# Regrouped RG-LRU gate blocks with a hand-laid PSUM bank table and a reordered mix schedule on SP, ACT, DVE and PE

A Trainium2 kernel in raw Bass, reviewed for correctness before it was run.

## The reference

~~~python
import jax, jax.numpy as jnp
from jax import lax
import numpy as np
D_MODEL = 1024
BATCH = 1
SEQ = 512
DEPTH = 2
CHUNK = 64
LEFT_CHUNKS = 8
BAND = LEFT_CHUNKS + 1
N_HEADS = 16
HEAD_DIM = D_MODEL // N_HEADS
D_ATT = N_HEADS * HEAD_DIM
REL_CLIP = 128
N_REL = 2 * REL_CLIP + 1
D_RNN = ((4 * D_MODEL // 3 + 127) // 128) * 128
RNN_BLOCKS = 16
RNN_BLOCK_DIM = D_RNN // RNN_BLOCKS
CONV_WIDTH = 4
LRU_C = 8.0
D_FF = ((8 * D_MODEL // 3 + 127) // 128) * 128
EPS = 1e-6
IN_SPLITS = (D_RNN, 2 * D_RNN, 2 * D_RNN + D_ATT, 2 * D_RNN + 2 * D_ATT,
             2 * D_RNN + 3 * D_ATT, 2 * D_RNN + 3 * D_ATT + D_MODEL)
D_IN = 2 * D_RNN + 3 * D_ATT + 2 * D_MODEL
kernel_name = "hybrid_rglru_chunkattn_macaron"
def rms_norm(x, g):
    xf = x.astype(jnp.float32)
    ms = jnp.mean(xf * xf, axis=-1, keepdims=True)
    return (xf * lax.rsqrt(ms + EPS) * g.astype(jnp.float32)).astype(x.dtype)
def swiglu(h, w_gate, w_up, w_down):
    return (jax.nn.silu(h @ w_gate) * (h @ w_up)) @ w_down
def causal_depthwise_conv(x, w, b):
    S = x.shape[1]
    xp = jnp.pad(x, ((0, 0), (CONV_WIDTH - 1, 0), (0, 0)))
    out = b
    for j in range(CONV_WIDTH):
        out = out + xp[:, j:j + S] * w[j]
    return out
def block_diag_linear(x, w, b):
    B, S, _ = x.shape
    xb = x.reshape(B, S, RNN_BLOCKS, RNN_BLOCK_DIM)
    return jnp.einsum('bshi,hij->bshj', xb, w).reshape(B, S, D_RNN) + b
def rg_lru(x, w_a, b_a, w_x, b_x, lam):
    r = jax.nn.sigmoid(block_diag_linear(x, w_a, b_a).astype(jnp.float32))
    i = jax.nn.sigmoid(block_diag_linear(x, w_x, b_x).astype(jnp.float32))
    log_a = -LRU_C * r * jax.nn.softplus(-lam.astype(jnp.float32))
    a = jnp.exp(log_a)
    inp = jnp.sqrt(-jnp.expm1(2.0 * log_a)) * (i * x.astype(jnp.float32))
    def combine(left, right):
        a_l, b_l = left
        a_r, b_r = right
        return a_l * a_r, a_r * b_l + b_r
    _, h = lax.associative_scan(combine, (a, inp), axis=1)
    return h.astype(x.dtype)
def rel_bias_index():
    q_pos = np.arange(CHUNK)[:, None]
    k_pos = np.arange(BAND * CHUNK)[None, :] - LEFT_CHUNKS * CHUNK
    return np.clip(q_pos - k_pos, -REL_CLIP, REL_CLIP) + REL_CLIP
def chunked_attention(q, k, v, rel_table):
    B, S, H, Dh = q.shape
    N = S // CHUNK
    qc = q.reshape(B, N, CHUNK, H, Dh)
    pad = ((0, 0), (LEFT_CHUNKS, 0), (0, 0), (0, 0), (0, 0))
    kp = jnp.pad(k.reshape(B, N, CHUNK, H, Dh), pad)
    vp = jnp.pad(v.reshape(B, N, CHUNK, H, Dh), pad)
    band_idx = np.arange(N)[:, None] + np.arange(BAND)[None, :]
    kb = kp[:, band_idx].reshape(B, N, BAND * CHUNK, H, Dh)
    vb = vp[:, band_idx].reshape(B, N, BAND * CHUNK, H, Dh)
    valid = np.repeat(band_idx >= LEFT_CHUNKS, CHUNK, axis=1)
    bias = rel_table.astype(jnp.float32)[:, rel_bias_index()]
    s = jnp.einsum('bnqhd,bnkhd->bhnqk', qc, kb).astype(jnp.float32) * (HEAD_DIM ** -0.5)
    s = s + bias[None, :, None]
    s = jnp.where(valid[None, None, :, None, :], s, -1e30)
    p = jax.nn.softmax(s, axis=-1).astype(v.dtype)
    o = jnp.einsum('bhnqk,bnkhd->bnqhd', p, vb)
    return o.reshape(B, S, H * Dh)
def setup_inputs(seed: int = 0) -> dict:
    key = jax.random.key(seed)
    ks = jax.random.split(key, 32)
    nrm = lambda k, shape, scale: jax.random.normal(k, shape, jnp.float32) * scale
    gain = lambda k, shape: 1.0 + 0.02 * jax.random.normal(k, shape, jnp.float32)
    u = jax.random.uniform(ks[9], (DEPTH, D_RNN), jnp.float32, minval=0.9, maxval=0.999)
    a0 = u ** (1.0 / LRU_C)
    return {
        "x": nrm(ks[0], (BATCH, SEQ, D_MODEL), 1.0),
        "norm_ffn1": gain(ks[1], (DEPTH, D_MODEL)),
        "ffn1_w_gate": nrm(ks[2], (DEPTH, D_MODEL, D_FF), D_MODEL ** -0.5),
        "ffn1_w_up": nrm(ks[3], (DEPTH, D_MODEL, D_FF), D_MODEL ** -0.5),
        "ffn1_w_down": nrm(ks[4], (DEPTH, D_FF, D_MODEL), D_FF ** -0.5),
        "norm_mix": gain(ks[5], (DEPTH, D_MODEL)),
        "w_in": nrm(ks[6], (DEPTH, D_MODEL, D_IN), D_MODEL ** -0.5),
        "gate_bias": nrm(ks[7], (DEPTH, 2 * D_MODEL), 0.01),
        "conv_w": nrm(ks[8], (DEPTH, CONV_WIDTH, D_RNN), CONV_WIDTH ** -0.5),
        "conv_b": nrm(ks[10], (DEPTH, D_RNN), 0.01),
        "rg_w_a": nrm(ks[11], (DEPTH, RNN_BLOCKS, RNN_BLOCK_DIM, RNN_BLOCK_DIM), RNN_BLOCK_DIM ** -0.5),
        "rg_b_a": nrm(ks[12], (DEPTH, D_RNN), 0.01),
        "rg_w_x": nrm(ks[13], (DEPTH, RNN_BLOCKS, RNN_BLOCK_DIM, RNN_BLOCK_DIM), RNN_BLOCK_DIM ** -0.5),
        "rg_b_x": nrm(ks[14], (DEPTH, D_RNN), 0.01),
        "rg_lambda": jnp.log(a0) - jnp.log1p(-a0),
        "w_up_a": nrm(ks[15], (DEPTH, D_RNN, D_MODEL), D_RNN ** -0.5),
        "q_gain": gain(ks[16], (DEPTH, HEAD_DIM)),
        "k_gain": gain(ks[17], (DEPTH, HEAD_DIM)),
        "rel_table": nrm(ks[18], (DEPTH, N_HEADS, N_REL), 0.1),
        "w_up_b": nrm(ks[19], (DEPTH, D_ATT, D_MODEL), D_ATT ** -0.5),
        "w_out": nrm(ks[20], (DEPTH, D_MODEL, D_MODEL), D_MODEL ** -0.5),
        "norm_ffn2": gain(ks[21], (DEPTH, D_MODEL)),
        "ffn2_w_gate": nrm(ks[22], (DEPTH, D_MODEL, D_FF), D_MODEL ** -0.5),
        "ffn2_w_up": nrm(ks[23], (DEPTH, D_MODEL, D_FF), D_MODEL ** -0.5),
        "ffn2_w_down": nrm(ks[24], (DEPTH, D_FF, D_MODEL), D_FF ** -0.5),
    }
def reference(x, norm_ffn1, ffn1_w_gate, ffn1_w_up, ffn1_w_down, norm_mix, w_in, gate_bias,
              conv_w, conv_b, rg_w_a, rg_b_a, rg_w_x, rg_b_x, rg_lambda, w_up_a,
              q_gain, k_gain, rel_table, w_up_b, w_out,
              norm_ffn2, ffn2_w_gate, ffn2_w_up, ffn2_w_down):
    B, S, _ = x.shape
    for l in range(DEPTH):
        x = x + 0.5 * swiglu(rms_norm(x, norm_ffn1[l]), ffn1_w_gate[l], ffn1_w_up[l], ffn1_w_down[l])
        h = rms_norm(x, norm_mix[l])
        proj = h @ w_in[l]
        xr, yr, q, k, v, g_a, g_b = jnp.split(proj, IN_SPLITS, axis=-1)
        hr = rg_lru(causal_depthwise_conv(xr, conv_w[l], conv_b[l]),
                    rg_w_a[l], rg_b_a[l], rg_w_x[l], rg_b_x[l], rg_lambda[l])
        y_a = (jax.nn.gelu(yr) * hr) @ w_up_a[l]
        qh = rms_norm(q.reshape(B, S, N_HEADS, HEAD_DIM), q_gain[l])
        kh = rms_norm(k.reshape(B, S, N_HEADS, HEAD_DIM), k_gain[l])
        vh = v.reshape(B, S, N_HEADS, HEAD_DIM)
        y_b = chunked_attention(qh, kh, vh, rel_table[l]) @ w_up_b[l]
        gates = jnp.concatenate([g_a, g_b], axis=-1) + gate_bias[l]
        gate_a = jax.nn.sigmoid(gates[..., :D_MODEL])
        gate_b = jax.nn.sigmoid(gates[..., D_MODEL:])
        x = x + (gate_a * y_a + gate_b * y_b) @ w_out[l]
        x = x + 0.5 * swiglu(rms_norm(x, norm_ffn2[l]), ffn2_w_gate[l], ffn2_w_up[l], ffn2_w_down[l])
    return x
_drawn_inputs = setup_inputs
def setup_inputs(seed=0):
    import zlib
    import numpy as np
    out = dict(_drawn_inputs(seed))
    spreads = {}
    factors = {'norm_ffn1': 4.392,
     'norm_mix': 5.79,
     'gate_bias': 8.0,
     'rg_b_a': 23.293,
     'rg_b_x': 8.0,
     'q_gain': 8.0,
     'k_gain': 8.0,
     'rel_table': 7.362,
     'norm_ffn2': 4.984,
     'conv_b': 3.129}
    for name, (base, spread) in spreads.items():
        noise = np.random.default_rng([zlib.crc32(name.encode()), seed]).standard_normal(out[name].shape)
        drawn = base * np.exp(spread * noise) if base else spread * noise
        out[name] = __import__('jax').numpy.asarray(drawn.astype(out[name].dtype))
    for name, factor in factors.items():
        out[name] = (out[name] * factor).astype(out[name].dtype)
    return out
~~~

## The kernel before

This version passed the check below.

Parts that the change does not touch are left out, as marked.

~~~python
from contextlib import ExitStack
import numpy as np
import concourse.bass as bass
from concourse import mybir
F32, F32R = mybir.dt.float32, mybir.dt.float32r
ACT, ALU = mybir.ActivationFunctionType, mybir.AluOpType
P = 128
D, S, DEPTH = 1024, 512, 2
HEADS, HD, CHUNK = 16, 64, 64
REL_CLIP, CONV, LRU_C, EPS = 128, 4, 8.0, 1e-6
RNN = ((4 * D // 3 + P - 1) // P) * P
RB = RNN // 16
FF = ((8 * D // 3 + P - 1) // P) * P
KD, KR, KF, KS = D // P, RNN // P, FF // P, S // P
PAIR = 2 * P
TURNS = FF // PAIR
SLOTS, AHEAD = 4, 3
IDLE_TURNS = (16, 4)
CW = 4 * PAIR
XR0, YR0, Q0 = 0, RNN, 2 * RNN
K0, V0, G0 = Q0 + D, Q0 + 2 * D, Q0 + 3 * D
NB = RNN // RB
REST, MAIN = P - RB, KR
GROUPS = [[0, 1], [2, 3, 11], [4, 5, 12], [6, 7, 13], [8, 9, 10, 14, 15]]
GATED = [b for group in GROUPS for b in group]
HELD = 4
ORDER = np.concatenate([np.r_[t * RB:(t + 1) * RB, MAIN * RB + t * REST:MAIN * RB + (t + 1) * REST] for t in range(KR)])
def pieces(b):
    first, last = (b - MAIN) * RB, (b - MAIN + 1) * RB
    return [(t, RB + max(first - t * REST, 0), RB + min(last - t * REST, REST), max(t * REST - first, 0))
            for t in range(first // REST, (last - 1) // REST + 1)]
def rest_of(t):
    return [b for b in range(MAIN, NB) if any(p[0] == t for p in pieces(b))]
def moved(l, b, step):
    turn = (b - MAIN) % step
    return 16 * (sum(len(pieces(n)) for n in range(MAIN + turn, b + 1, step))
                 + l * sum(len(pieces(n)) for n in range(MAIN + turn, NB, step)))
def gates_through(l, b):
    return l * 2 * NB + 2 * (GATED.index(b) + 1)
G8 = [(0, 4), (4, 8)]
G22 = [(0, 4), (4, 8), (8, 12), (12, 16), (16, 20), (20, 22)]
G11A = [(0, 4), (4, 8), (8, 11)]
G11B = [(0, 3), (3, 6), (6, 9), (9, 11)]
UP_A = [G11A, G11A, G11B, G11B]
XR_CHUNKS = (KR // 2) * len(G8) + 1
FFN_CHUNKS = TURNS * 4 + (KD // 2) * len(G22)
MIX_CHUNKS = 2 * XR_CHUNKS + len(GROUPS) + sum(map(len, UP_A)) + 2 * KD + 2 * KD + KD + KD + KD
CHUNKS = 2 * FFN_CHUNKS + MIX_CHUNKS
BEFORE_ATTENTION = FFN_CHUNKS + MIX_CHUNKS - 3 * KD
PAR, NPAR = {}, 0
for _name, _n in (("ffn1_next", KD), ("mix", KD), ("ffn2", KD), ("gate", 2 * KD), ("conv_w", CONV * KR),
                  ("conv_b", KR), ("b_a", NB), ("b_x", NB), ("lam", KR), ("q_gain", 1), ("k_gain", 1)):
    PAR[_name] = NPAR
    NPAR += _n
RELW = 2 * REL_CLIP + 1
RELPAD = 3 * P - 1
RELROW = 5 * P
SCRATCH = 2048
LINE = 512
SMALL_END = 190
TURNED = [(0, KS * P, (0,)), (KS * P, KS * P, (1, 3)), (2 * KS * P, 2 * P, (2,))]
LATE, EARLY = (2, 3), (1, 0)
ENDS = [(0, KD // 2), (KD // 2, KD - 2), (KD - 2, KD - 1), (KD - 1, KD)]
BANDS_HELD = 3
HALF_LN2 = 0.5 * float(np.log(2.0))
TINY = 1e-37
PER_TURN = {"hi_made": 4, "lo_made": 4, "chunk_begun": 4, "for_dve": 4, "silu_made": 2, "to_split": 2,
# ... lines 68 to 77 left out
class Counts:
# ... lines 79 to 92 left out
    def next(self, sem, by=1):
        self.step(sem, by)
        return self.now(sem)
    def enter(self, kind, table, reg, first=0):
        self.open[kind] = (table, first, {n: c.n for n, c in self.all.items()})
        for n, c in self.all.items():
            c.loops[kind] = (reg, table.get(n, 0))
            c.n -= first * table.get(n, 0)
    def leave(self, kind, passes):
        table, first, before = self.open.pop(kind)
        for n, c in self.all.items():
# ... lines 104 to 108 left out
def trunk(nc, x_in, w_gate1, w_up1, w_down1, w_in, rg_band, w_up_a, w_up_b, w_out, w_gate2, w_up2, w_down2,
          params, rel_rev, first_gain, out):
    rel_rows = nc.dram_tensor("rel_rows", (DEPTH * HEADS, RELROW), F32)
    rel_band = nc.dram_tensor("rel_band", (DEPTH * HEADS, P, S), F32)
    ctx = ExitStack()
    with ctx:
        def sb(name, shape, dt=F32):
            return ctx.enter_context(nc.sbuf_tensor(name, shape, dt))
        def views(*parts):
            made = []
            with ExitStack() as scope:
                for n, (name, shape, dt) in enumerate(parts):
                    made.append(scope.enter_context(nc.sbuf_tensor(name, shape, dt)))
            return made
        def sem(name):
            return ctx.enter_context(nc.semaphore(name))
# ... lines 125 to 146 left out
        R = KR * S
# ... lines 148 to 158 left out
        TRI, N = P * (KS * (KS + 1) // 2), KD * S
# ... lines 160 to 172 left out
        ps = ctx.enter_context(nc.psum_tensor("ps", [P, 8, S], F32))
# ... lines 174 to 198 left out
        counted = {
            "hi_made": hi_made, "lo_made": lo_made, "chunk_begun": chunk_begun, "for_act": for_act,
            "silu_made": silu_made, "for_dve": for_dve, "square_made": square_made, "square_used": square_used, "square_split": square_split, "norm_hi": norm_hi, "norm_split": norm_split,
             "u_split": u_split, "gate_made": gate_made,
            "rstd_made": rstd_made,
# ... lines 204 to 216 left out
        x_loaded = [sem(f"x_loaded{n}") for n in range(2 * KS)]
        rel_loaded, rel_padded, rel_stored, consts_made = (
            sem("rel_loaded"), sem("rel_padded"), sem("rel_stored"), sem("consts_made"))
        out_made, out_stored = [sem(f"out_made{h}") for h in range(2)], sem("out_stored")
        end_turned = [sem(f"end_turned{h}") for h in range(2)]
        def end_block(n, c):
            if c == 0:
                return ps[:, n * KS // 2:(n + 1) * KS // 2, :]
            a, b = ENDS[c]
            return ps[:, 2 * (c - 1) + n, 0:KS // 2 * (b - a) * P].rearrange("p (t w) -> p t w", t=KS // 2)
        STARTS = {"lo_made": SLOTS}
        def counts(**starts):
            return Counts(counted, {**STARTS, **starts})
        def mix_bank(n):
            return 2 + n % 6
        def in_turn(*order):
            bank, n = {}, 2
            for kind, first, last in order:
                for t in range(first, last):
                    bank[kind, t] = mix_bank(n)
                    n += 1
            return bank
        BANK = in_turn(("xr", 0, 6), ("gate", 0, 4), ("xr", 6, 8), ("gate", 4, 10), ("xr", 8, 10), ("gate", 10, 16),
                       ("xr", 10, 11), ("gate", 16, 22), ("yr", 0, 2), ("gate", 22, 32), ("yr", 2, KR), ("g", 0, KD),
                       ("ua", 0, KD), ("qk", 0, 2 * KD))
        V_BANKS = [4, 5, 2, 3, 6, 4, 5, 7]
        UB_T, OUT_T = 0, KD
        TURN_BANK, OUT_BANK, GB_BANK = ((4, 5), (1, 3), (4, 5)), 6, 7
        def score_at(t, e, i):
            b = {3: 2 * e + 1, 2: 2 * e, 1: TURN_BANK[2][e] if t else 2 * e + 1, 0: 2 * e}[i]
            at = 3 * P if i == 0 and t else 0
            return b, slice(at, at + (i + 1) * P)
        block = ctx.enter_context(nc.Block())
        @block.sync
        def _(sp):
            C = counts(lo_made=0)
            place = [0]
            def load(src, shape, held=P):
                s = place[0] % SLOTS
                place[0] += 1
# ... lines 257 to 260 left out
            def rows(w, kt):
                return w.rearrange("l (k p) n -> p (l k) n", p=P)
            def pairs(w, kt, l, col, n_pairs, groups):
                v_ = rows(w, kt)
# ... lines 265 to 267 left out
            def ffn(w_gate, w_up, w_down, l, behind_first=None):
                g_, u_ = rows(w_gate, KD), rows(w_up, KD)
                if behind_first:
                    for w in (g_, u_):
                        for a, b in G8:
                            load(w[:, bass.ds(l * KD + a, 4), 0:PAIR], (4, PAIR))
                            if w is g_ and a == 0:
# ... lines 275 to 282 left out
                pairs(w_down, KF, l, 0, KD // 2, G22)
            def u_moves(l, b):
                slot = (b - MAIN) % HELD
                sp.wait_ge(u_split, l * KR + pieces(b)[-1][0] + 1)
                if b - MAIN >= HELD:
                    sp.wait_ge(for_act, KD + gates_through(l, b - HELD))
                for t, first, last, to in pieces(b):
                    sp.dma_start(block_u[slot][to:to + last - first, :, :].bitcast(F32),
                                 u_parts[first:last, :, t, :].bitcast(F32)).then_inc(u_moved[slot], 16)
            def gates_move(l, b):
                sp.wait_ge(gate_made, gates_through(l, b))
                for t, first, last, to in pieces(b):
                    sp.dma_start(i_and_r[first:last, :, t, :],
                                 block_gates[(b - MAIN) % 2][to:to + last - first, :, :]
                                 ).then_inc(gates_moved[(b - MAIN) % 2], 16)
            def x_in_tiles():
# ... lines 299 to 303 left out
            for l in range(DEPTH):
# ... lines 305 to 311 left out
                bands = rg_band.rearrange("l p n -> p l n")
                def gate_weights(n):
                    first = 2 * RB * sum(len(group) for group in GROUPS[:n])
                    last = first + 2 * RB * len(GROUPS[n])
                    load(bands[:, bass.ds(l, 1), first:last], (1, last - first), RB)
                def half_pair(base, j, g):
                    a, b = G8[g]
                    load(win[:, bass.ds(l * KD + a, b - a), base + j * PAIR:base + (j + 1) * PAIR], (b - a, PAIR))
                def last_tile(base):
                    load(win[:, bass.ds(l * KD, KD), base + (KR - 1) * P:base + KR * P], (KD, P))
                pairs(w_in, KD, l, XR0, 3, G8)
                gate_weights(0)
                pairs(w_in, KD, l, XR0 + 3 * PAIR, 1, G8)
                gate_weights(1)
                pairs(w_in, KD, l, XR0 + 4 * PAIR, 1, G8)
                gate_weights(2)
                last_tile(XR0)
                u_moves(l, 11)
                gate_weights(3)
                half_pair(YR0, 0, 0)
                u_moves(l, 12)
                half_pair(YR0, 0, 1)
                gates_move(l, 11)
                gate_weights(4)
                u_moves(l, 13)
                half_pair(YR0, 1, 0)
                half_pair(YR0, 1, 1)
                gates_move(l, 12)
                half_pair(YR0, 2, 0)
                u_moves(l, 14)
                half_pair(YR0, 2, 1)
                gates_move(l, 13)
                half_pair(YR0, 3, 0)
                u_moves(l, 15)
                half_pair(YR0, 3, 1)
                half_pair(YR0, 4, 0)
                gates_move(l, 14)
                gates_move(l, 15)
                half_pair(YR0, 4, 1)
                last_tile(YR0)
                pairs(w_in, KD, l, G0, KD // 2, G8)
                pairs(w_up_a, KR, l, 0, KD // 2, UP_A)
                pairs(w_in, KD, l, Q0, KD, G8)
                sp.wait_ge(band_masked, C.next(band_masked))
                sp.wait_ge(rel_stored, 32)
                def band_of(head):
                    n = head % BANDS_HELD
                    rows_ = rel_band[:, :, :].rearrange("h p n -> p h n")[:, bass.ds(l * HEADS + head, 1), :]
                    for p_, w_ in ((0, S - CHUNK), (CHUNK, S)):
                        sp.dma_start(bias_of[n][p_:p_ + CHUNK, 0:w_].rearrange("p (a n) -> p a n", a=1),
                                     rows_[p_:p_ + CHUNK, :, 0:w_]).then_inc(band_loaded[n], 16)
                for head in range(BANDS_HELD):
                    band_of(head)
# ... lines 365 to 393 left out
        def _(pool):
            C = counts()
# ... lines 396 to 419 left out
        def _(act):
            C = counts()
# ... lines 422 to 429 left out
            def col(name, j=0):
                return par[:, PAR[name] + j:PAR[name] + j + 1]
            def hi_of(dst, src):
                act.wait_ge(to_split, C.next(to_split))
                nc.scalar.activation(dst, src, ACT.Copy).then_inc(split_hi, C.made(split_hi))
# ... lines 435 to 451 left out
            def high(t, src, gain):
                nc.scalar.activation(h_hi[:, t, :], src, ACT.Identity, scale=gain).then_inc(split_hi, C.made(split_hi))
            def renewed(t, b, gain):
                C.step(bank_read[b])
                act.wait_ge(bank_read[b], C.now(bank_read[b]))
                high(t, x[:, t, :], gain)
                squared(t, x[:, t, :])
            def ffn(gains, ends=False, first=None, behind=None, ahead=2):
                sum_high()
                ring(ahead)
# ... lines 462 to 517 left out
            for l in range(DEPTH):
# ... lines 519 to 532 left out
                def conv_hi(t):
                    C.step(bank_read[BANK["xr", t]])
                    act.wait_ge(bank_read[BANK["xr", t]], C.now(bank_read[BANK["xr", t]]))
                    nc.scalar.activation(u_hi[:, t, :], u[:, t, :], ACT.Copy).then_inc(split_hi, C.made(split_hi))
                def gates(*blocks):
                    for b in blocks:
                        n = b - MAIN
                        if n >= 0 and (l or n >= 2):
                            act.wait_ge(gates_moved[n % 2], moved(l, b, 2) - 16 * len(pieces(b)))
                        for g in range(2):
# ... lines 543 to 547 left out
                            nc.scalar.activation(dst, ps[0:RB, BANK["gate", 2 * GATED.index(b) + g], :],
                                                 ACT.Sigmoid, bias=col("b_x" if g else "b_a", b)[0:RB, :]
                                                 ).then_inc(gate_made, C.made(gate_made))
                def decayed(first, last):
                    for m in range(first, last):
                        act.wait_ge(gated, C.next(gated))
                        nc.scalar.activation(scan[:, m, :], r[:, m, :], ACT.Tanh, scale=decay[:, 0, m:m + 1]
# ... lines 555 to 567 left out
                conv_init(3)
                ring()
                conv_hi(2)
                conv_hi(3)
                ring()
                conv_init(4)
                conv_init(5)
                ring()
                gates(0, 1)
                conv_hi(4)
                conv_hi(5)
                ring(2)
                act.wait_ge(decay_made, C.next(decay_made))
                conv_init(6)
                conv_init(7)
                ring()
                gates(2, 3, 11)
                conv_hi(6)
                conv_hi(7)
                ring(2)
                conv_init(8)
                conv_init(9)
                ring()
                gates(4, 5, 12)
                conv_hi(8)
                conv_hi(9)
                ring(2)
                conv_init(10)
                gates(6, 7)
                conv_hi(10)
                gates(13)
                ring()
                decayed(0, 2)
                ring()
                decayed(2, 4)
                ring()
                gates(8, 9, 10, 14, 15)
                ring()
                decayed(4, KR)
                act.preload_act_table_set("natural_log_exp_and_others")
                act.wait_ge(tanh_made, C.now(tanh_made))
                for m in range(KR + 2):
                    if m >= 2:
                        act.wait_ge(diff_made, C.next(diff_made))
                        nc.scalar.activation(scan[:, m - 2, :], scan[:, m - 2, :], ACT.Exp, scale=0.5, bias=HALF_LN2
                                             ).then_inc(drive_made, C.made(drive_made))
                    if m < KR:
                        nc.scalar.activation(gate[:, m % 2, :], scan[:, m, :], ACT.Ln, bias=1.0)
                        nc.scalar.activation(scan[:, m, :], scan[:, m, :], ACT.Ln, bias=TINY
                                             ).then_inc(logs_made, C.made(logs_made))
                        nc.scalar.activation(r[:, m, :], r[:, m, :], ACT.Exp, scale=decay[:, 1, m:m + 1])
                    if m % 2 and m <= KR:
                        ring()
                ring()
                for t in range(KR + 2):
                    if t < KR:
                        b = BANK["yr", t]
                        C.step(bank_read[b])
                        act.wait_ge(bank_read[b], C.now(bank_read[b]))
                        nc.scalar.activation(y[:, t, :], y[:, t, :], ACT.Gelu_apprx_tanh
                                             ).then_inc(gelu_made, C.made(gelu_made))
                    if t == KR:
                        act.preload_act_table_set("sigmoid_and_others")
                    if t >= 2:
                        hi_of(ya_hi[:, t - 2, :], tmp[:, t % 2, :])
                    if t in (1, 3, 5, 7, 9, 11):
                        ring()
                for t in range(KD):
                    if t % 2 == 0 and t:
                        ring()
                    b = BANK["g", t]
                    C.step(bank_read[b])
                    act.wait_ge(bank_read[b], C.now(bank_read[b]))
                    nc.scalar.activation(ya_out[:, t, :], ya_out[:, t, :], ACT.Sigmoid, bias=col("gate", t)
                                         ).then_inc(ga_act, C.made(ga_act))
                for j in range(KD // 2):
                    ring(len(UP_A[j]))
                for t in range(KD):
                    C.step(bank_read[BANK["ua", t]])
                act.preload_act_table_set("natural_log_exp_and_others")
                def head_rstd(t, ahead):
                    if t >= 2:
                        act.wait_ge(qk_made, C.next(qk_made))
                    summed(ahead)
                    nc.scalar.activation(gate[:, t % 2, :], ps[:, t % 2, :], ACT.Ln, scale=1.0 / HD, bias=EPS
                                         ).then_inc(bank_read[t % 2], C.made(bank_read[t % 2]))
                    act.wait_ge(bank_read[t % 2], C.now(bank_read[t % 2]))
                    nc.scalar.activation(gate[:, t % 2, :], gate[:, t % 2, :], ACT.Exp, scale=-0.5
                                         ).then_inc(qk_rstd, C.made(qk_rstd))
                for t in range(0, 2 * KD, 2):
                    ring(2)
                    for n in (t, t + 1):
                        b = BANK["qk", n]
                        part = qk[n // KD][:, n % KD, :]
                        C.step(bank_read[b])
                        act.wait_ge(bank_read[b], C.now(bank_read[b]))
# ... lines 664 to 728 left out
        def _(dve):
            C = counts(square_used=2)
# ... lines 731 to 757 left out
            def renewed(t, gain):
# ... lines 759 to 762 left out
                summed(t)
            def ffn(gain, ends=False, behind=None):
                with dve.Fori(0, TURNS) as i:
                    C.enter("turn", PER_TURN, i)
                    for m in range(2):
                        dve.wait_ge(for_dve, C.next(for_dve))
                        nc.vector.tensor_tensor(gate[:, m, :], ps[:, m, :], rstd, ALU.mult
                                                ).then_inc(bank_read[m], C.made(bank_read[m]))
                    for m in range(2):
                        dve.wait_ge(split_lo, C.now(split_lo, 1 - m))
                        dve.wait_ge(for_dve, C.next(for_dve))
                        nc.vector.tensor_tensor(tmp[:, m, :], ps[:, 2 + m, :], rstd, ALU.mult
                                                ).then_inc(bank_read[2 + m], C.made(bank_read[2 + m]))
# ... lines 776 to 787 left out
                for t in range(KD):
                    dve.wait_ge(for_dve, C.next(for_dve))
                    nc.vector.scalar_tensor_tensor(x[:, t, :], ps[:, 4 + t % 4, :], 0.5, x[:, t, :], ALU.mult, ALU.add
                                                   ).then_inc(bank_read[4 + t % 4], C.made(bank_read[4 + t % 4]))
# ... lines 792 to 821 left out
            for l in range(DEPTH):
# ... lines 823 to 862 left out
                def xr_out(b):
                    dve.wait_ge(for_dve, C.next(for_dve))
                    nc.vector.tensor_tensor(ps[:, b, :], ps[:, b, :], rstd_mix[:, :], ALU.mult
                                            ).then_inc(xr_scaled, C.made(xr_scaled))
                def scaled(dst, b):
                    dve.wait_ge(for_dve, C.next(for_dve))
                    nc.vector.tensor_tensor(dst, ps[:, b, :], rstd_mix[:, :], ALU.mult
                                            ).then_inc(bank_read[b], C.made(bank_read[b]))
# ... lines 871 to 882 left out
                def yr_out(t):
                    scaled(y[:, t, :], BANK["yr", t])
                def ga_out(t):
                    scaled(ya_out[:, t, :], BANK["g", t])
                def u_made(*tiles):
                    for t in tiles:
                        xr_out(BANK["xr", t])
                    dve.wait_ge(xr_scaled, C.now(xr_scaled))
                    if tiles[0] == 2:
                        dve.wait_ge(col_turned, C.next(col_turned))
                        nc.vector.tensor_copy(rstd_col[:, :], ps[:, 1, 0:S:P]).then_inc(bank_read[1], C.made(bank_read[1]))
                    for t in tiles:
                        conv(t)
                    for t in tiles:
                        dve.wait_ge(split_hi, C.next(split_hi))
                        nc.vector.tensor_tensor(u_lo[:, t, :], u[:, t, :], u_hi[:, t, :].bitcast(F32), ALU.subtract
                                                ).then_inc(u_split, C.made(u_split))
                def u_gated(*tiles):
                    for t in tiles:
                        for b in rest_of(t):
                            dve.wait_ge(gates_moved[(b - MAIN) % 2], moved(l, b, 2))
                        nc.vector.tensor_tensor(u[:, t, :], u[:, t, :], i_gate[:, t, :], ALU.mult
                                                ).then_inc(gated, C.made(gated))
                u_made(0, 1)
                u_made(2, 3)
                u_made(4, 5)
                u_made(6, 7)
                u_made(8, 9)
                u_gated(0, 1)
                u_made(10)
                u_gated(2, 3)
                yr_out(0)
                yr_out(1)
                u_gated(4, 5, 6, 7, 8, 9, 10)
                for m in range(KR + 3):
                    if m in (3, 7, 11):
                        yr_out((m + 1) // 2)
                        yr_out((m + 1) // 2 + 1)
                    if m < KR:
                        dve.wait_ge(logs_made, C.next(logs_made))
                        nc.vector.tensor_tensor(scan[:, m, :], scan[:, m, :], gate[:, m % 2, :], ALU.subtract
                                                ).then_inc(diff_made, C.made(diff_made))
                    if m >= 3:
                        n = m - 3
                        dve.wait_ge(drive_made, C.next(drive_made))
                        nc.vector.tensor_tensor(scan[:, n, :], scan[:, n, :], u[:, n, :], ALU.mult
                                                ).then_inc(scan_step, C.made(scan_step))
                        dve.wait_ge(scan_step, C.now(scan_step))
                        nc.vector.tensor_tensor_scan(scan[:, n, :], r[:, n, :], scan[:, n, :], 0.0, ALU.mult, ALU.add
                                                     ).then_inc(scan_step, C.made(scan_step))
                dve.wait_ge(scan_step, C.now(scan_step))
                def gated_h(t):
                    dve.wait_ge(gelu_made, C.next(gelu_made))
                    nc.vector.tensor_tensor(tmp[:, t % 2, :], y[:, t, :], scan[:, t, :], ALU.mult
                                            ).then_inc(to_split, C.made(to_split))
                yr_out(8)
# ... lines 939 to 942 left out
                for t in range(KR):
                    if t in (7, 9):
                        ga_out(t // 9 * 2)
                        ga_out(t // 9 * 2 + 1)
                    lo_of(ya_lo[:, t, :], tmp[:, t % 2, :], ya_hi[:, t, :])
                    if t + 2 < KR:
                        dve.wait_ge(split_lo, C.now(split_lo))
# ... lines 950 to 956 left out
                for t in range(KD):
                    b = BANK["ua", t]
                    dve.wait_ge(for_dve, C.next(for_dve))
                    dve.wait_ge(ga_act, C.next(ga_act))
                    nc.vector.tensor_tensor(ya_out[:, t, :], ps[:, b, :], ya_out[:, t, :], ALU.mult
# ... lines 962 to 1017 left out
                def v_out(half):
                    for t in range(KS):
                        b = V_BANKS[half * KS + t]
                        dve.wait_ge(for_dve, C.next(for_dve))
                        nc.vector.tensor_tensor(v[:, t, half * S:(half + 1) * S], ps[:, b, :],
                                                rstd_col[:, t:t + 1].to_broadcast([P, S]), ALU.mult
# ... lines 1024 to 1051 left out
                def merged(t):
                    b = mix_bank(UB_T + t)
                    dve.wait_ge(for_dve, C.next(for_dve))
                    dve.wait_ge(gb_act, C.next(gb_act))
                    nc.vector.tensor_tensor(tmp[:, t % 2, :], ps[:, b, :], gb_out[:, t, :], ALU.mult
# ... lines 1057 to 1067 left out
                for t in range(KD):
                    b = mix_bank(OUT_T + t)
                    dve.wait_ge(for_dve, C.next(for_dve))
                    nc.vector.tensor_tensor(x[:, t, :], ps[:, b, :], x[:, t, :], ALU.add
                                            ).then_inc(bank_read[b], C.made(bank_read[b]))
# ... lines 1073 to 1080 left out
        def _(pe):
            C = counts(square_used=2)
# ... lines 1083 to 1099 left out
            gate_in = {}
            def bank_free(b):
                pe.wait_ge(bank_read[b], C.now(bank_read[b]))
                if b in gate_in:
                    pe.wait_ge(gate_made, gate_in.pop(b))
            def pair(groups, kt, banks, hi, lo, ready, wait, behind=None):
                for g, (a, z) in enumerate(groups):
                    s = chunk()
                    for m, b in enumerate(banks):
                        if g == 0:
                            bank_free(b)
                        for kk in range(a, z):
                            if wait and m == 0:
                                pe.wait_ge(split_lo, C.next(split_lo))
                            ins = product(b, *columns(s, (kk - a) * PAIR, m), hi[:, kk, :], lo[:, kk, :],
# ... lines 1115 to 1145 left out
            def ending(g):
# ... lines 1147 to 1150 left out
                if g == 2:
# ... lines 1152 to 1155 left out
                    end_turn(1)
            def ffn(ends=False):
                C.step(rstd_made)
                pair(G8, KD, (0, 1), h_hi, h_lo, for_dve, True)
# ... lines 1160 to 1174 left out
            def x_turned(part):
                for n in range(KS):
                    pe.wait_ge(x_loaded[part * KS + n], 16)
                    for t in range(part * KD // 2, (part + 1) * KD // 2):
                        ins = pe.transpose(ps[:, t, n * P:(n + 1) * P], x_tok[:, n, t * P:(t + 1) * P], ident[:, :])
                        if n == KS - 1:
                            ins.then_inc(for_act, C.made(for_act))
                            C.step(bank_read[t])
                    if not part and n < KS - 1:
                        turning(IDLE_TURNS[1], n + 1)
            x_turned(0)
            x_turned(1)
            for l in range(DEPTH):
                final = l == DEPTH - 1
                ffn()
                def norm_behind(g):
                    if g == 1:
                        summed(0)
                def columns_turned(g):
                    if g == 0:
                        pe.wait_ge(rstd_made, C.next(rstd_made))
                        pe.wait_ge(bank_read[1], C.now(bank_read[1]))
                        for n in range(KS):
                            at = slice(n * P, (n + 1) * P)
                            ins = pe.transpose(ps[:, 1, at], rstd_mix[:, at], ident[:, :])
                        ins.then_inc(col_turned, C.made(col_turned))
                        C.step(bank_read[1])
                def xr(t, **how):
                    pair(G8, KD, (BANK["xr", t], BANK["xr", t + 1]), h_hi, h_lo, for_dve, t == 0, **how)
                def yr(t):
                    pair(G8, KD, (BANK["yr", t], BANK["yr", t + 1]), h_hi, h_lo, for_dve, False)
                def gates(group):
                    s = chunk()
                    for n, b in enumerate(group):
                        if b < MAIN:
                            pe.wait_ge(u_split, l * KR + b + 1)
                            x_hi, x_lo = u_hi[0:RB, b, :], u_lo[0:RB, b, :]
                        else:
                            slot = (b - MAIN) % HELD
                            pe.wait_ge(u_moved[slot], moved(l, b, HELD))
                            x_hi, x_lo = block_u[slot][0:RB, 0, :], block_u[slot][0:RB, 1, :]
                        for g in range(2):
                            to, at = BANK["gate", 2 * GATED.index(b) + g], (2 * n + g) * RB
                            bank_free(to)
                            w_hi, w_lo = whi[0:RB, s, at:at + RB], wlo[0:RB, s, at:at + RB]
                            ins = pe.matmul(ps[0:RB, to, :], w_hi, x_lo, start=True, stop=False)
                            if not begun[0]:
                                ins.then_inc(chunk_begun, C.made(chunk_begun))
                                begun[0] = True
                            pe.matmul(ps[0:RB, to, :], w_hi, x_hi, start=False, stop=False)
                            pe.matmul(ps[0:RB, to, :], w_lo, x_hi, start=False, stop=True
                                      ).then_inc(for_act, C.made(for_act))
                            gate_in[to] = gates_through(l, b) - 1 + g
                xr(0, behind=norm_behind)
                xr(2, behind=columns_turned)
                xr(4)
                gates(GROUPS[0])
                xr(6)
                gates(GROUPS[1])
                xr(8)
                gates(GROUPS[2])
                single(BANK["xr", KR - 1], h_hi, h_lo, for_dve)
                gates(GROUPS[3])
                yr(0)
                gates(GROUPS[4])
                yr(2)
                yr(4)
                yr(6)
                yr(8)
                single(BANK["yr", KR - 1], h_hi, h_lo, for_dve)
                for t in range(0, KD, 2):
                    pair(G8, KD, (BANK["g", t], BANK["g", t + 1]), h_hi, h_lo, for_dve, False)
                for t in range(0, KD, 2):
                    pair(UP_A[t // 2], KR, (BANK["ua", t], BANK["ua", t + 1]), ya_hi, ya_lo, for_dve,
                         t == 0)
                def head_sums(t):
                    for n in (t, t + 1):
                        C.step(square_made)
                        pe.wait_ge(square_split, C.next(square_split))
                        pe.wait_ge(bank_read[n % 2], C.now(bank_read[n % 2]))
                        pe.matmul(ps[:, n % 2, :], ones_head[:, :], square_lo[:, n % 2, :], start=True, stop=False)
                        pe.matmul(ps[:, n % 2, :], ones_head[:, :], square_hi[:, n % 2, :], start=False, stop=True
                                  ).then_inc(square_used, C.made(square_used))
                        C.step(bank_read[n % 2])
                for t in range(0, 2 * KD, 2):
                    pair(G8, KD, (BANK["qk", t], BANK["qk", t + 1]), h_hi, h_lo, for_dve, False)
                    if t:
                        head_sums(t - 2)
                def scores(t, blocks):
                    for i in blocks:
                        for e in range(2):
                            b, _ = score_at(t, e, i)
                            if i or not t:
                                pe.wait_ge(bank_read[b], C.now(bank_read[b]))
                        for e in range(2):
# ... lines 1270 to 1276 left out
                for half in range(2):
                    for a in range(0, KD, 2):
                        s = chunk()
                        for t in range(KS):
# ... lines 1281 to 1294 left out
                            if a == KD - 2:
                                ins.then_inc(for_dve, C.made(for_dve))
                                C.step(bank_read[b])
                        if (half, a) == (0, 0):
# ... lines 1299 to 1358 left out
                for m in range(2):
                    b = mix_bank(UB_T + m)
                    for kk in range(*G8[1]):
                        ins = product(b, *columns(s, (kk - G8[1][0]) * PAIR, m), o_hi[:, kk, :], o_lo[:, kk, :],
                                      False, kk == KD - 1)
                    ins.then_inc(for_dve, C.made(for_dve))
                    C.step(bank_read[b])
                for t in range(2, KD, 2):
# ... lines 1367 to 1375 left out
def kernel(**inputs):
    import concourse.bacc as bacc
    from concourse.bass_utils import run_bass_kernel_spmd as run
    a = {n: np.ascontiguousarray(v) for n, v in inputs.items()}
    def tiles(v):
        return v.reshape(DEPTH, -1, P).transpose(0, 2, 1)
    def blocks(v):
# ... lines 1383 to 1402 left out
    args = [nc.dram_tensor(n, v.shape, mybir.dt.from_np(v.dtype), kind="ExternalInput").ap()
            for n, v in arrays.items()]
    args.append(nc.dram_tensor("out", (1, S, D), F32, kind="ExternalOutput").ap())
# ... lines 1406 to 1408 left out
~~~

## The change

The change puts the gate matmuls on four PSUM banks (6, 7, 0, 1), so that they no longer take turns with the `xr` projections and `yr(0)`. It regroups the gate blocks so that the remainder blocks 11 to 15 come when their `u` pieces have been moved, and tucks the last gate group behind the first half of `yr(0)`. The SP moves, the ACT order of gates, tanh and gelu, and the DVE gating order are rearranged to match, so that PE waits less between the recurrent branch and the projections.

~~~diff
--- before.py
+++ after.py
@@ -20,9 +20,9 @@
 XR0, YR0, Q0 = 0, RNN, 2 * RNN
 K0, V0, G0 = Q0 + D, Q0 + 2 * D, Q0 + 3 * D
 NB = RNN // RB
 REST, MAIN = P - RB, KR
-GROUPS = [[0, 1], [2, 3, 11], [4, 5, 12], [6, 7, 13], [8, 9, 10, 14, 15]]
+GROUPS = [[0, 1], [2, 3], [4, 5, 11], [6, 7, 12, 13], [8, 14, 9, 15, 10]]
 GATED = [b for group in GROUPS for b in group]
 HELD = 4
 ORDER = np.concatenate([np.r_[t * RB:(t + 1) * RB, MAIN * RB + t * REST:MAIN * RB + (t + 1) * REST] for t in range(KR)])
 def pieces(b):
@@ -228,18 +228,13 @@
         def counts(**starts):
             return Counts(counted, {**STARTS, **starts})
         def mix_bank(n):
             return 2 + n % 6
-        def in_turn(*order):
-            bank, n = {}, 2
-            for kind, first, last in order:
-                for t in range(first, last):
-                    bank[kind, t] = mix_bank(n)
-                    n += 1
-            return bank
-        BANK = in_turn(("xr", 0, 6), ("gate", 0, 4), ("xr", 6, 8), ("gate", 4, 10), ("xr", 8, 10), ("gate", 10, 16),
-                       ("xr", 10, 11), ("gate", 16, 22), ("yr", 0, 2), ("gate", 22, 32), ("yr", 2, KR), ("g", 0, KD),
-                       ("ua", 0, KD), ("qk", 0, 2 * KD))
+        def laid(kind, *banks):
+            return {(kind, t): b for t, b in enumerate(banks)}
+        BANK = {**laid("xr", 2, 3, 4, 5, 2, 3, 4, 5, 2, 3, 4), **laid("gate", *[6, 7, 0, 1] * (NB // 2)),
+                **laid("yr", 5, 2, 7, 6, 3, 4, 5, 2, 7, 6, 3), **laid("g", 4, 5, 6, 7, 2, 3, 4, 5),
+                **laid("ua", 6, 7, 2, 3, 4, 5, 6, 7), **laid("qk", *[mix_bank(n) for n in range(2 * KD)])}
         V_BANKS = [4, 5, 2, 3, 6, 4, 5, 7]
         UB_T, OUT_T = 0, KD
         TURN_BANK, OUT_BANK, GB_BANK = ((4, 5), (1, 3), (4, 5)), 6, 7
         def score_at(t, e, i):
@@ -323,31 +318,31 @@
                 gate_weights(0)
                 pairs(w_in, KD, l, XR0 + 3 * PAIR, 1, G8)
                 gate_weights(1)
                 pairs(w_in, KD, l, XR0 + 4 * PAIR, 1, G8)
+                u_moves(l, 11)
                 gate_weights(2)
                 last_tile(XR0)
-                u_moves(l, 11)
                 gate_weights(3)
+                u_moves(l, 12)
                 half_pair(YR0, 0, 0)
-                u_moves(l, 12)
+                gate_weights(4)
                 half_pair(YR0, 0, 1)
-                gates_move(l, 11)
-                gate_weights(4)
                 u_moves(l, 13)
                 half_pair(YR0, 1, 0)
                 half_pair(YR0, 1, 1)
-                gates_move(l, 12)
+                gates_move(l, 11)
                 half_pair(YR0, 2, 0)
                 u_moves(l, 14)
                 half_pair(YR0, 2, 1)
+                u_moves(l, 15)
+                gates_move(l, 12)
                 gates_move(l, 13)
                 half_pair(YR0, 3, 0)
-                u_moves(l, 15)
+                gates_move(l, 14)
                 half_pair(YR0, 3, 1)
+                gates_move(l, 15)
                 half_pair(YR0, 4, 0)
-                gates_move(l, 14)
-                gates_move(l, 15)
                 half_pair(YR0, 4, 1)
                 last_tile(YR0)
                 pairs(w_in, KD, l, G0, KD // 2, G8)
                 pairs(w_up_a, KR, l, 0, KD // 2, UP_A)
@@ -579,32 +574,29 @@
                 ring(2)
                 act.wait_ge(decay_made, C.next(decay_made))
                 conv_init(6)
                 conv_init(7)
+                gates(2, 3)
                 ring()
-                gates(2, 3, 11)
                 conv_hi(6)
                 conv_hi(7)
                 ring(2)
                 conv_init(8)
                 conv_init(9)
+                gates(4, 5, 11)
                 ring()
-                gates(4, 5, 12)
                 conv_hi(8)
                 conv_hi(9)
-                ring(2)
+                ring()
                 conv_init(10)
                 gates(6, 7)
                 conv_hi(10)
-                gates(13)
-                ring()
+                gates(12, 13)
+                ring(2)
                 decayed(0, 2)
-                ring()
-                decayed(2, 4)
-                ring()
-                gates(8, 9, 10, 14, 15)
-                ring()
-                decayed(4, KR)
+                gates(8, 14, 9, 15, 10)
+                ring(2)
+                decayed(2, KR)
                 act.preload_act_table_set("natural_log_exp_and_others")
                 act.wait_ge(tanh_made, C.now(tanh_made))
                 for m in range(KR + 2):
                     if m >= 2:
@@ -617,21 +609,26 @@
                                              ).then_inc(logs_made, C.made(logs_made))
                         nc.scalar.activation(r[:, m, :], r[:, m, :], ACT.Exp, scale=decay[:, 1, m:m + 1])
                     if m % 2 and m <= KR:
                         ring()
-                ring()
-                for t in range(KR + 2):
-                    if t < KR:
+                def gelu(*tiles):
+                    for t in tiles:
                         b = BANK["yr", t]
                         C.step(bank_read[b])
                         act.wait_ge(bank_read[b], C.now(bank_read[b]))
                         nc.scalar.activation(y[:, t, :], y[:, t, :], ACT.Gelu_apprx_tanh
                                              ).then_inc(gelu_made, C.made(gelu_made))
-                    if t == KR:
+                ring()
+                gelu(0, 1, 2, 3)
+                ring()
+                gelu(4, 5, 6, 7)
+                ring()
+                gelu(8, 9, 10)
+                for t in range(KR):
+                    hi_of(ya_hi[:, t, :], tmp[:, t % 2, :])
+                    if t == 2:
                         act.preload_act_table_set("sigmoid_and_others")
-                    if t >= 2:
-                        hi_of(ya_hi[:, t - 2, :], tmp[:, t % 2, :])
-                    if t in (1, 3, 5, 7, 9, 11):
+                    if t in (1, 4, 7, 10):
                         ring()
                 for t in range(KD):
                     if t % 2 == 0 and t:
                         ring()
@@ -907,14 +904,12 @@
                 u_made(2, 3)
                 u_made(4, 5)
                 u_made(6, 7)
                 u_made(8, 9)
-                u_gated(0, 1)
                 u_made(10)
-                u_gated(2, 3)
+                u_gated(0, 1, 2, 3, 4, 5, 6, 7, 8, 9, 10)
                 yr_out(0)
                 yr_out(1)
-                u_gated(4, 5, 6, 7, 8, 9, 10)
                 for m in range(KR + 3):
                     if m in (3, 7, 11):
                         yr_out((m + 1) // 2)
                         yr_out((m + 1) // 2 + 1)
@@ -1200,10 +1195,10 @@
                         ins.then_inc(col_turned, C.made(col_turned))
                         C.step(bank_read[1])
                 def xr(t, **how):
                     pair(G8, KD, (BANK["xr", t], BANK["xr", t + 1]), h_hi, h_lo, for_dve, t == 0, **how)
-                def yr(t):
-                    pair(G8, KD, (BANK["yr", t], BANK["yr", t + 1]), h_hi, h_lo, for_dve, False)
+                def yr(t, **how):
+                    pair(G8, KD, (BANK["yr", t], BANK["yr", t + 1]), h_hi, h_lo, for_dve, False, **how)
                 def gates(group):
                     s = chunk()
                     for n, b in enumerate(group):
                         if b < MAIN:
@@ -1234,10 +1229,9 @@
                 xr(8)
                 gates(GROUPS[2])
                 single(BANK["xr", KR - 1], h_hi, h_lo, for_dve)
                 gates(GROUPS[3])
-                yr(0)
-                gates(GROUPS[4])
+                yr(0, behind=lambda g: g == 0 and gates(GROUPS[4]))
                 yr(2)
                 yr(4)
                 yr(6)
                 yr(8)
@@ -1250,9 +1244,9 @@
                 def head_sums(t):
                     for n in (t, t + 1):
                         C.step(square_made)
                         pe.wait_ge(square_split, C.next(square_split))
-                        pe.wait_ge(bank_read[n % 2], C.now(bank_read[n % 2]))
+                        bank_free(n % 2)
                         pe.matmul(ps[:, n % 2, :], ones_head[:, :], square_lo[:, n % 2, :], start=True, stop=False)
                         pe.matmul(ps[:, n % 2, :], ones_head[:, :], square_hi[:, n % 2, :], start=False, stop=True
                                   ).then_inc(square_used, C.made(square_used))
                         C.step(bank_read[n % 2])
~~~

## The check

The check is the build for the chip, then a run in the instruction-level simulator with its race detector on. The run must end, and the outputs must be finite and agree with the reference within bounds. The ways it can end:

A. it passes
B. a data race: two accesses to the same memory (SBUF, PSUM or DRAM) that nothing orders, a PSUM bank conflict among them
C. a semaphore race: a wait that different increments can meet, or an increment or clear that is not ordered with a wait and can change what the wait sees
D. deadlock or hang: instructions wait on each other for ever, whether the build finds the cycle, the simulator stops, or the run times out
E. NaN or inf turns up in an output or on the way
F. wrong values: finite, but they differ from the reference by more than the check allows
G. a read of memory that was never written or still holds another tile's data, or an access out of bounds
H. the build refuses the kernel: no space, an operand or instruction that the hardware rules do not allow, or a check of the builder such as low-precision accumulation
I. the chip stops the program with an error

## The review, before the run

**Weight ring on ACT (highest risk).** PE, SP and the weight splitting all count the same chunk sequence. `MIX_CHUNKS` is unchanged at 97: `len(GROUPS)` is still 5, and every weight is still loaded in the same number of pieces. The number of chunks that ACT's `ring` prepares in the mix must therefore stay the same too.

- Old, after the `ring()` that follows `conv_init(9)`: `ring(2)`, `ring()`, `ring()`, `ring()`, `ring()`, which is 6 units.
- New, over the same stretch: `ring()`, `ring(2)`, `ring(2)`, which is 5 units.
- Log/exp loop: 6 in both.
- Gelu and `hi_of` part: old 1 + 6; new 3 + 4, from `t in (1, 4, 7, 10)`. Both are 7.
- `g` loop: 3 in both. `UP_A` and `qk` are unchanged.

From `conv_init(3)` to the end of the `g` loop this is 31 before and 30 now. No other line of ACT changes, so nothing visible gives the unit back. Each layer leaves ACT one chunk further behind.

**What the shortage does.** Number the chunks from `xr(0)`: G0 is 6, G1 9, G2 12, G3 14, y0a 15, G4 16, y0b 17. Let H be the chunks ready before the first visible `ring()`.

- Old: `gates_move(l, 14)` stands behind the load of chunk 24. That load needs chunk 20 split, and ACT has made H+15 chunks before `decayed(4, KR)`. So H is at least 6, and the old lead of 2 is kept to the end of `g` (6+31-35).
- New, layer 0: `gates(12, 13)` needs `gates_move(l, 11)`, which is behind the load of chunk 19, so chunk 15 must be split. ACT has made H+10 = 16, which just suffices. `decayed(2, KR)` needs load 23, hence chunk 19. ACT has made H+14 = 20, which again just suffices.
- New, layer 1: if H was 6 and is now 5, only chunks 0 to 14 are made before `gates(12, 13)`. ACT then waits on `gates_moved[0]`, SP waits for the split of chunk 15, and that split waits for a `ring` behind ACT's own wait.

A larger lead would only move the stop later. The last chunks of the run would never be split, and PE would wait for them for ever. The FFN in between, now one chunk short, may stop earlier still.

**Block 10's gates.** `GATED` now ends in 15, 10. `u_gated(10)` waits only for block 15's move, whose `gate_made` threshold is 30, not 32. Order still follows indirectly. `gates_move(l, 15)` comes after load 23, which needs chunk 19, and that `ring` follows `gates(..., 10)` on in-order ACT. This is thin but closed.

**PSUM banks.**
- Per bank, users follow in program order: bank 2 has xr0, xr4, xr8, yr1, yr7, g4, ua2. `bank_free` covers each handover.
- Gate banks are never 5 or 2, so G4 between the halves of `yr(0)` does not disturb the open accumulation.
- Banks 0 and 1 follow the norm sum and the column transpose, ordered by `rstd_made` and `bank_read[1]`.
- `head_sums` now calls `bank_free`, which also consumes `gate_in` for banks 0 and 1.
- `yr(2)` on 7, 6 waits for block 15.
- `qk` starts at `mix_bank(0)`, as before (old n = 72), so the attention banks are unmoved.

**Moves.** `u_moves(l, 15)` reuses slot 0 after `KD + gates_through(l, 11)` = 8 + 14 `for_act` counts, correct for the new order. `block_gates` reuse is guarded by `gates_moved`. SP's chunk order (y0a, G4, y0b) matches PE if `behind` runs after a group's products, as its other uses suggest.

**Gelu and tables.** `gated_h` still waits for `gelu_made`, and `tmp` reuse for `split_lo`. The sigmoid preload comes after the last gelu. The arithmetic is unchanged.

Least trusted place: the `ring` calls from `conv_hi(9)` to `decayed(2, KR)`. The reservation is that `ring`'s body and the rest of ACT are not shown.

A 9%, B 6%, C 1%, D 80%, E 1%, F 1%, G 1%, H 1%, I 0%.

Forecast: D.

## The result

The version deadlocked.

~~~text
DeadlockException: Deadlock detected!
simulate(): machine quiescent with 47 timeline(s) still parked — deadlock:
  core 0 I-1031: parked on SemWait { wait: SyncWait { sync_type: semaphore, id: 100, ant_name: Some("hi_made"), wait_mode: sem_ge_reg, wait_value: None, wait_reg: Some("Pool_tmp_1028") }, receive_overhead_ns: 35 }
  core 0 I-1032: parked on DeviceAcquire { device: Engine { engine: Pool, component: WAIT_STAGE }, role: OTHER, parts: DeviceParts { mask: 65535, mode: 0 } }
  core 0 I-15599: parked on DeviceAcquire { device: Engine { engine: PE, component: WAIT_STAGE }, role: OTHER, parts: DeviceParts { mask: 65535, mode: 0 } }
  core 0 I-15599: parked on SemWait { wait: SyncWait { sync_type: semaphore, id: 101, ant_name: Some("lo_made"), wait_mode: sem_ge_imm, wait_value: Some(469), wait_reg: None }, receive_overhead_ns: 29 }
  core 0 I-15600: parked on DeviceAcquire { device: Engine { engine: PE, component: WAIT_STAGE }, role: OTHER, parts: DeviceParts { mask: 65535, mode: 0 } }
  core 0 I-15601: parked on DeviceAcquire { device: Engine { engine: PE, component: WAIT_STAGE }, role: OTHER, parts: DeviceParts { mask: 65535, mode: 0 } }
  core 0 I-15602: parked on DeviceAcquire { device: Engine { engine: PE, component: WAIT_STAGE }, role: OTHER, parts: DeviceParts { mask: 65535, mode: 0 } }
  core 0 I-15603: parked on DeviceAcquire { device: Engine { engine: PE, component: WAIT_STAGE }, role: OTHER, parts: DeviceParts { mask: 65535, mode: 0 } }
  core 0 I-15604: parked on DeviceAcquire { device: Engine { engine: PE, component: WAIT_STAGE }, role: OTHER, parts: DeviceParts { mask: 65535, mode: 0 } }
  core 0 I-15605: parked on DeviceAcquire { device: Engine { engine: PE, component: WAIT_STAGE }, role: OTHER, parts: DeviceParts { mask: 65535, mode: 0 } }
  core 0 I-15606: parked on DeviceAcquire { device: Engine { engine: PE, component: WAIT_STAGE }, role: OTHER, parts: DeviceParts { mask: 65535, mode: 0 } }
  core 0 I-15613: parked on DeviceAcquire { device: Engine { engine: PE, component: WAIT_STAGE }, role: OTHER, par
~~~

## The repair

A later version passed the same check. Against the failing version:

~~~diff
--- before.py
+++ after.py
@@ -590,18 +590,19 @@
                 conv_init(10)
                 gates(6, 7)
                 conv_hi(10)
                 gates(12, 13)
                 ring(2)
                 decayed(0, 2)
                 gates(8, 14, 9, 15, 10)
                 ring(2)
                 decayed(2, KR)
+                ring()
                 act.preload_act_table_set("natural_log_exp_and_others")
                 act.wait_ge(tanh_made, C.now(tanh_made))
                 for m in range(KR + 2):
                     if m >= 2:
                         act.wait_ge(diff_made, C.next(diff_made))
                         nc.scalar.activation(scan[:, m - 2, :], scan[:, m - 2, :], ACT.Exp, scale=0.5, bias=HALF_LN2
                                              ).then_inc(drive_made, C.made(drive_made))
                     if m < KR:
                         nc.scalar.activation(gate[:, m % 2, :], scan[:, m, :], ACT.Ln, bias=1.0)
~~~

## Why

**The fault.** The weight ring is a chain. SP loads chunks, ACT's `ring` prepares them in order, Pool waits on `hi_made`, and PE waits on `lo_made`. PE still consumes the same number of chunks per layer, but the change gave ACT one `ring` unit fewer per layer.

From `conv_init(3)` to `decayed(...)`, ACT's calls are:

- Before: 1, 1, 1, 2, 1, 2, 1, 2, 1, 1, 1, 1, which is 15 units.
- After: 1, 1, 1, 2, 1, 2, 1, 1, 2, 2, which is 14 units.

The old pair `ring(2)` and `ring()` after `conv_hi(9)` and `gates(13)` became `ring()` and `ring(2)`, an even exchange. The three single calls around `decayed(0, 2)`, `decayed(2, 4)` and the last gate group became one `ring(2)`. That lost one unit.

The rest balances. The log/exp loop has 6 in both versions. The gelu and `hi_of` part has 1 + 6 before and 3 + 4 after. The `g` loop has 3 in both. The stretch falls from 31 to 30.

**The message.** With KR = 11, TURNS = 11 and `len(G22)` = 6, `FFN_CHUNKS` is 44 + 24 = 68 and `MIX_CHUNKS` is 97. `CHUNKS` is therefore 233, and two layers need 466. ACT is one short in each layer, so 464 are prepared.

PE's counter starts `lo_made` at `SLOTS` = 4, since `counts(square_used=2)` leaves `STARTS` in force. If each chunk raises `lo_made` once, the first chunk never prepared, the 465th, has the wait value 4 + 465 = 469. The tool prints exactly that: PE on `lo_made` with `wait_value: Some(469)`, and Pool on `hi_made`.

In code order, ACT's shortened stretch lies in the mix of each layer, and all its later `ring` calls follow it. As the matching wait value bears out, they take the next chunk in ACT's own order, so the deficit is carried along. PE's wait for chunk 465 comes in its second-layer `ffn2`, after all of that. Until then ACT's lead hid the loss. At the end PE waits for `lo_made`, Pool waits for `hi_made`, and by the count no `ring` call remains to raise it.

**The repair.** It adds one `ring()` after `decayed(2, KR)`. That brings the stretch back to 31 and the run to 466 prepared chunks. It supplies the missing increments and removes no wait, so it cures the fault.

The new `GROUPS`, the hand-laid `BANK` table, the SP move order, the last gate group behind `yr(0)`, the merged `u_gated` and the `bank_free` in `head_sums` all stay in the passing version. None of them caused the deadlock. Whether another place for the extra call would also pass is not run.

**Not settled.** The bodies of `ring` and `chunk` and most of the Pool block are left out. That Pool raises `lo_made` after seeing `hi_made` is inferred. Pool's wait value is in a register, and the list is cut off, so ACT's own state at the end is not visible.

## On a chip

It would hang a chip as well: the engines run separate instruction streams ordered only by semaphores, so PE would wait for a `lo_made` value that no instruction produces and the execute would time out. This rests on the count in the code and on the Trainium skill's "Debugging Trainium Hangs" page, which lists an unsatisfiable set of semaphore waits as a cause of kernel hangs; it was not run on a chip.

## The review in hindsight

The review was right in letter and cause. The step that decided it was counting `ring` units on both sides against an unchanged `MIX_CHUNKS`: "this is 31 before and 30 now". It also named the stretch of ACT whose end the repair extends.

Its first place for the stop was wrong. It derived "H is at least 6" and then wrote "the old lead of 2 is kept", using a lower bound as a value. From that it placed a stop at `gates(12, 13)` in layer 1, if H was 6. By its own rule that point needs H of at least 6 in layer 1, and the failing run went past it, so under the rule H was at least 7 in layer 0, if the leads of the two layers differ by the lost unit alone. Its remark that the FFN in between "may stop earlier still" did not come true either.

The fallback sentence was the true one: "The last chunks of the run would never be split, and PE would wait for them for ever." Carrying it through the constants already shown (466 chunks, two short, a start of 4) would have given the wait value 469 before the run.

## What to carry to other kernels

When a schedule is reordered around a hand-placed producer call such as `ring(n)`, total the calls on both sides per layer and compare them with the consumer's total; if the consumer's total is unchanged, the sum must stay too, and an equal sum does not by itself show that the new order is safe. A run-ahead lead can hide a shortfall for a long time, so the stop may come at the last chunks of the run, far from the edited lines. Multiply the shortfall by the trips and compute the first wait that cannot be met: the run cannot get past it, though a cycle of waits may stop it earlier, and it can be matched with the tool's wait value.
